# A change to a kernel

A Trainium2 kernel in raw Bass. Each change is traced through the code before it is run; then its result is given, and at the end why.

## The inputs

From the reference program:

~~~python
D_MODEL = 1024
BATCH = 1
SEQ = 256
DEPTH = 2
HEAD_DIM = 64
ROPE_THETA = 10000.0
EPS = 1e-6
Q_BLOCK = 128
A_HEADS = 4
MOBA_BLOCK = 256
MOBA_TOPK = 3
B_HEADS = 8
B_KV_HEADS = 2
WINDOW = 128
C_HEADS = 4
C_HALF = HEAD_DIM // 2
N_BRANCH = 3
D_FF = 2816
CONV_W = 3
A_W = A_HEADS * HEAD_DIM
B_QW = B_HEADS * HEAD_DIM
B_KVW = B_KV_HEADS * HEAD_DIM
C_W = C_HEADS * HEAD_DIM
IN_SIZES = (A_W, A_W, A_W, B_QW, B_KVW, B_KVW, C_W, C_W, C_W, N_BRANCH * D_MODEL)
IN_COLS = sum(IN_SIZES)
SPLIT_POINTS = tuple(np.cumsum(IN_SIZES)[:-1].tolist())
RWKV_HEADS = 8
RWKV_HEAD_DIM = 64
RWKV_WIDTH = RWKV_HEADS * RWKV_HEAD_DIM
DECAY_LORA = 64
AAA_LORA = 64
GATE_LORA = 128
RWKV_GN_EPS = 64e-5
RWKV_COLS = 3 * RWKV_WIDTH + DECAY_LORA + AAA_LORA + GATE_LORA
CONF_WIDTH = 256
CONF_CONV_WIDTH = 31
CONF_COLS = 2 * CONF_WIDTH
SHORT_WIDTH = 256
SHORT_CONV_WIDTH = 3
SHORT_COLS = 3 * SHORT_WIDTH
N_BRANCHES = 3
GATE_COLS = N_BRANCHES * D_MODEL
N_EXPERTS = 8
TOP_K = 2
def setup_inputs(seed=0):
    out = dict(first_inputs(seed))
    for name, value in second_inputs(seed + 1).items():
        if name != "x":
            out[name + "_2"] = value
    return out
def setup_inputs(seed=0):
    import zlib
    import numpy as np
    out = dict(_drawn_inputs(seed))
    spreads = {}
    factors = {'qn_a': 7.883,
     'kn_a': 8.0,
     'qn_b': 8.0,
     'kn_b': 8.0,
     'sinks': 7.046,
     'qn_c': 3.396,
     'kn_c': 3.256,
     'subln': 3.274,
     'conv_b': 4.725,
     'rwkv_w2_2': 8.0,
     'rwkv_a0_2': 5.546,
     'rwkv_k_k_2': 43.535,
     'rwkv_k_a_2': 7.489,
     'rwkv_ln_g_2': 30.483,
     'rwkv_ln_b_2': 29.517,
     'conf_dw_b_2': 5.206,
     'conf_ln_g_2': 21.696,
     'conf_ln_b_2': 23.408}
    for name, (base, spread) in spreads.items():
        noise = np.random.default_rng([zlib.crc32(name.encode()), seed]).standard_normal(out[name].shape)
        drawn = base * np.exp(spread * noise) if base else spread * noise
        out[name] = __import__('jax').numpy.asarray(drawn.astype(out[name].dtype))
    for name, factor in factors.items():
        out[name] = (out[name] * factor).astype(out[name].dtype)
    return out
~~~

## The kernel

This version passes the check below. Parts that the changes do not touch are left out, as marked.

~~~python
from contextlib import ExitStack
import numpy as np
import concourse.bass as bass
from concourse import mybir
F32 = mybir.dt.float32
F32R = mybir.dt.float32r
ALU = mybir.AluOpType
ACT = mybir.ActivationFunctionType
AX = mybir.AxisListType
P = 128
SEQ = 256
TB = SEQ // P
D = 1024
KT = D // P
# ... lines 15 to 19 left out
UNIT = 2048
# ... lines 21 to 30 left out
N_IN1 = 21
N_PROJ = 4
N_OUT = 4
LAYER1 = N_IN1 + N_PROJ + N_OUT + 3 * FJ
N_IN2 = 24
# ... lines 36 to 40 left out
MOE_0 = MIX2_1 + MIX2
N_UNITS = MOE_0 + N_EXP * FFN
RING = 4
# ... lines 44 to 61 left out
BRANCHES = {"b1": [(c, b) for c in range(4) for b in (0, 1)] + [(c, 2) for c in range(4)],
# ... lines 63 to 66 left out
        self.at = [i % early if i < turnover else (i - turnover) % late for i in range(FFN)]
# ... lines 68 to 84 left out
HOME = homes()
# ... lines 86 to 90 left out
        self.at, self.size = {}, 0
    def add(self, name, width):
        self.at[name] = (self.size, width)
# ... lines 94 to 114 left out
class Steps:
# ... lines 116 to 118 left out
    def done(self, *key):
        self.now += 1
        self.steps[key] = (self.kind, self.now - self.start)
        return self.sem, 1
    def _value(self, kind, n, lag=0):
        if kind == "once":
            return n
        base, per = self.known.get("base", 1), self.known.get("per", 1)
        if kind == "turn":
            return self.where["turn"] * per + (base - lag * per + n)
        return self.where["turns"] * per + (base + n)
    def of(self, *key):
        return self.sem, self._value(*(self.steps.get(key) or self.known.get(key, ("once", 1))))
# ... lines 132 to 137 left out
    def enter(self):
        self.kind, self.start = "turn", self.now
        self.steps["base"] = self.now
# ... lines 141 to 146 left out
def emit(nc, known, stream, par_d, cst_d, rows_d, x_d, out_d, n_stages):
    ctx = ExitStack()
    with ctx:
# ... lines 150 to 154 left out
        ring = sb("ring", RING * UNIT)
        ring_at = nc.sbuf_base - 4 * RING * UNIT
        par = sb("par", PAR.size)
        cst = sb("cst", CST.size)
        norm_rows = sb("norm_rows", 2 * D)
        group_rows = sb("group_rows", 2 * 512)
        xres = sb("xres", TB * D)
        xT = sb("xT", KT * SEQ)
        xT_at = nc.sbuf_base - 4 * KT * SEQ
# ... lines 164 to 169 stand in the diff
        z_at = nc.sbuf_base - 4 * 21504
        def rounded(name, at, width, base=None):
            return nc.alloc_sbuf_tensor_at(name, [P, width], F32R, offset=(z_at if base is None else base) + 4 * at)[:, :]
        w_hi, w_lo = rounded("w_hi", 0, SPLIT * UNIT), rounded("w_lo", SPLIT * UNIT, SPLIT * UNIT)
        x_hi, x_lo = (rounded(n, a, KT * SEQ).rearrange("p (k n) -> p k n", k=KT)
                      for n, a in (("x_hi", 13440), ("x_lo", 15488)))
        h_hi, h_lo = (rounded(n, a, 1024).rearrange("p (b c n) -> p b c n", b=2, c=2)
                      for n, a in (("h_hi", 17536), ("h_lo", 18560)))
        w_hi_3, w_lo_3 = rounded("w_hi_3", 17408, UNIT), rounded("w_lo_3", 17408 + UNIT, UNIT)
        in_hi = rounded("in_hi", 17408, 2 * UNIT)
        ring_lo = rounded("ring_lo", 0, RING * UNIT, ring_at)
        x1_hi, x1_lo = (rounded(n, a, KT * SEQ, base).rearrange("p (k n) -> p k n", k=KT)
# ... lines 182 to 187 stand in the diff
            return w[:, (n % SPLIT) * UNIT:(n % SPLIT + 1) * UNIT]
        banks = [ctx.enter_context(nc.psum_tensor(f"bank{i}", [P, 512], F32))[:, :] for i in range(8)]
        def pr(name, i=0, n=1):
            a, _ = PAR.at[name]
# ... lines 192 to 203 left out
        T = steps("matmul_done")
        A = steps("scalar_done")
        V = steps("vector_done")
# ... lines 207 to 214 left out
        s_slot = [ctx.enter_context(nc.semaphore(f"slot{i}_loaded")) for i in range(RING + 2)]
        s_moe_slot = [ctx.enter_context(nc.semaphore(f"moe_slot{i}_loaded")) for i in range(MOE_RING)]
        block = ctx.enter_context(nc.Block())
        def home(h):
            return ring[:, h * UNIT:(h + 1) * UNIT] if h < RING else Z[:, 13312 + (h - RING) * UNIT:13312 + (h - RING + 1) * UNIT]
# ... lines 220 to 226 stand in the diff
            b = MOE_SLOT.at[i]
            return home(b) if b < RING else (yT, xT)[b - RING]
        def moe_loaded(i, e):
            b = MOE_SLOT.at[i]
            return s_moe_slot[b], e * (16 * MOE_SLOT.uses[b]) + 16 * MOE_SLOT.nth(i)
        def moe_part(w, i):
            b = MOE_PART.at[i]
            if b < SPLIT:
                return w[:, b * UNIT:(b + 1) * UNIT]
# ... lines 236 to 244 left out
        JOBS = []
# ... lines 246 to 255 left out
        PAIR_OF = {c + j: i for i, (c, m) in enumerate(QK_PAIRS) for j in range(m)}
        FIRST_STEP, VB_AT = 9, 7
        def attention_schedule():
# ... lines 259 to 271 left out
            for k in range(N_IN1):
# ... lines 273 to 319 left out
        gk = gates.rearrange("p (k n) -> p k n", k=24)
# ... lines 321 to 353 left out
        state = Z[:, 20480:20992].rearrange("p (t n) -> p t n", n=P)
# ... lines 355 to 375 left out
        def _(sp):
# ... lines 377 to 383 left out
            n_main = {1: LAYER1, 2: 2 * LAYER1, 3: FFN_0 + FFN, 4: MOE_0}[n_stages]
            ffn_starts = [l * LAYER1 + N_IN1 + N_PROJ + N_OUT for l in range(DEPTH)] + [FFN_0]
            for u in range(n_main):
                if HOME[u] in HOME[:u]:
                    user = max(w for w in range(u) if HOME[w] == HOME[u])
                    split = any(f <= user < f + FFN for f in ffn_starts)
                    sp.wait_ge(*(V.of("lo", user) if split else T.of("unit", user)))
                if HOME[u] >= RING:
                    l = u // LAYER1 if u < MIX2_0 else int(u >= MIX2_1)
                    sp.wait_ge(*(T.of("sumsq", l, len(QK_PAIRS) - 1) if u < MIX2_0 else T.of("o", l, 3)))
                sp.dma_start(slot(u), stream[u]).then_inc(s_slot[HOME[u]], 16)
# ... lines 395 to 397 left out
                if u == N_IN1:
                    for to, src, w, x, sem in sizes:
                        sp.dma_start(to[:, x:], src[:, x:]).then_inc(sem, 16)
            if n_stages == 4:
                def load(i, expert):
                    sp.dma_start(moe_slot(i), stream[expert * FFN + (MOE_0 + i)]).then_inc(s_moe_slot[MOE_SLOT.at[i]], 16)
                def first_free(i):
# ... lines 405 to 411 stand in the diff
                        user = MOE_SLOT.last_user(i)
                        if user >= 2:
                            sp.wait_ge(*V.of("moe_lo", user))
                        elif peeled:
                            sp.wait_ge(*(V.of("first_lo", user) if user >= 0 else first_free(i)))
# ... lines 417 to 442 left out
        def _(pe):
            mm = nc.tensor.matmul
            def turn_block(src, tag, l, tb, ready, free=None):
                pe.wait_ge(*ready)
                for k in range(KT):
                    if free and k % 2 == 0:
                        pe.wait_ge(*free(k))
# ... lines 450 to 453 left out
            def first_unit(src, tag, l, ready, cleared, u, w, x, ahead, weights=None):
# ... lines 455 to 458 left out
                if ahead:
                    pe.wait_ge(*V.of("lo", u))
# ... lines 461 to 464 left out
                if not ahead and not weights:
                    pe.wait_ge(*V.of("lo", u))
                product(0, range(ahead, KT))
                product(1, range(KT)).then_inc(*T.done("unit", u))
# ... lines 469 to 475 left out
            def features(bank, w, c, ks):
                wv = w.rearrange("p (k n) -> p k n", k=KT)
# ... lines 478 to 489 left out
            def tokens_split(bank, w, x, blocks=(0, 1), ready=None, ks=range(KT), weights=None):
                r = None
                for tb in blocks:
                    for k in ks:
# ... lines 494 to 497 left out
                        for a, b in ((0, 0), (0, 1), (1, 0)):
                            r = mm(bank[:, tb * SEQ:(tb + 1) * SEQ], x[b][:, k, tb * P:(tb + 1) * P],
                                   w[a][:, k * 256:(k + 1) * 256], start=(k == 0 and a == b), stop=(k == KT - 1 and a == 1))
# ... lines 501 to 517 left out
            def project(l, blk, splits, u0, last_ready, bank_free=None):
                k_at = [0, splits[0], splits[0] + splits[1]]
                unit_of = [(0, 1, 2, 3), (2, 3, 0, 1)][blk == "b2"]
                here = set()
                late = BRANCHES[blk][-1][1]
                for n, (c, b) in enumerate(BRANCHES[blk]):
                    bank = banks[4 + n % 4]
                    if n >= 4:
                        pe.wait_ge(*V.of("merged", blk, l, n - 4))
# ... lines 527 to 530 left out
                    for half in range(2):
                        for k in range(k_at[b], k_at[b] + splits[b]):
                            u = u0 + unit_of[k // 2]
                            if u not in here:
                                pe.wait_ge(*loaded(u))
                                here.add(u)
                            wv = slot(u).rearrange("p (c n) -> p c n", c=2)
                            col = (2 * c + half) * P
                            r = mm(bank[:, half * SEQ:(half + 1) * SEQ], wv[:, k % 2, col:col + P], yk[:, k, :],
                                   start=(k == k_at[b]), stop=(k == k_at[b] + splits[b] - 1))
                    r.then_inc(*T.done("branch", blk, l, n))
                    for k in range(k_at[b], k_at[b] + splits[b]):
                        T.same(("unit", u0 + unit_of[k // 2]), ("branch", blk, l, n))
            def project_out(l, blk, u0):
                at = 8 * BRANCHES[blk][0][1]
                steps = [(n, c, tb, half) for n in range(2) for c in range(2) for tb in range(TB) for half in range(2)]
                steps += [(n, c, tb, half) for tb in range(TB) for half in range(2) for n in (2, 3) for c in range(2)]
# ... lines 548 to 558 stand in the diff
                        r.then_inc(*T.done("rows", blk, l, tb, half))
                T.same(("rows", blk, l, 1, 1), ("unit", u))
            def block1(l):
                u0 = l * LAYER1
                if l == 0:
                    pe.wait_ge(s_head, 32)
                first_unit(wides["b1"], "b1", l, [V.of("normed", "b1", l, tb) for tb in range(TB)],
                           V.of("x_out", "f1", l - 1, 1) if l else None, u0, (first_hi, slot_lo(u0)), (x1_hi, x1_lo),
                           6 if l else 0, None if l else lambda k: V.of("lo_quarter", 0, 0, k // 2))
                def half(n, c):
# ... lines 569 to 571 left out
                    if c == 0:
                        pe.wait_ge(*V.of("lo", u))
# ... lines 574 to 576 left out
                    r = product(banks[4 + n % 2], (in_half(n), slot_lo(u)), (x1_hi, x1_lo), (c,))
                    if c:
                        r.then_inc(*T.done("unit", u))
                    if (n, c) == (1, 1):
                        turn_first("b1", l)
                for kind, n in SCHED:
# ... lines 583 to 600 left out
                    elif kind == "score":
                        br, h, ot, ob, qt, kt, base, kk_, vc = JOBS[n]
# ... lines 603 to 605 left out
                        q = qk[base:base + kk_, qt * SEQ:(qt + 1) * SEQ]
                        k = qk[base:base + kk_, kt * SEQ:(kt + 1) * SEQ]
# ... lines 608 to 618 left out
                    elif kind == "value" and JOBS[n][0] != "c0":
                        br, h, ot, ob, qt, kt, base, kk_, vc = JOBS[n]
# ... lines 621 to 634 left out
                pe.wait_ge(*A.of("in1", l, N_IN1 - 1))
                pe.wait_ge(*A.of("y", l, 5))
                project(l, "b1", (2, 4, 2), u0 + N_IN1, lambda: pe.wait_ge(*V.of("cnormed", l)))
# ... lines 638 to 641 left out
                for (kind, j), n in FFN_UNIT.items():
# ... lines 643 to 645 left out
                    pe.wait_ge(*V.of("lo", u))
# ... lines 647 to 653 left out
                    r.then_inc(*T.done("unit", u))
# ... lines 655 to 666 left out
            def swiglu():
                first_unit(xr, "f2", 0, [V.of("x1", 0, tb) for tb in range(TB)], V.of("lnres", "ln1", 0, 1), FFN_0, *ffn_parts(0), KT)
                for (kind, j), n in FFN_UNIT.items():
# ... lines 670 to 672 left out
                    pe.wait_ge(*V.of("lo", u))
# ... lines 674 to 680 left out
                    r.then_inc(*T.done("unit", u))
# ... lines 682 to 686 left out
            def rwkv(l, fill, conformer):
# ... lines 688 to 729 left out
                for p in range(TB):
                    if p:
                        pe.wait_ge(*A.of("o", l, 1))
                        pe.wait_ge(*V.of("state", l, 1))
# ... lines 734 to 787 left out
                    for cc in range(2):
# ... lines 789 to 794 left out
                        if c:
                            pe.wait_ge(*V.of("state", l, c - 1))
# ... lines 797 to 832 left out
            def mixer(l, u0):
# ... lines 834 to 839 left out
                def quarter(n, q):
                    u = u0 + n
                    if q == 0:
                        pe.wait_ge(*loaded(u))
                        pe.wait_ge(*(V.of("shift", l, n - 4) if n - 4 < 7 else A.of("in2", l, n - 4)))
                    r = features(banks[4 + n % 4], slot(u), q // 2, range(4 * (q % 2), 4 * (q % 2) + 4))
                    if q == 3:
                        r.then_inc(*T.done("unit", u))
                for n in range(1, 7):
                    pe.wait_ge(*V.of("lo", u0 + n))
                    if n == 2:
                        pe.wait_ge(*A.of("xT", "b2", l))
                        pe.wait_ge(*V.of("xT", "b2", l))
                    if n >= 4:
                        pe.wait_ge(*V.of("shift", l, n - 4))
                    features_split(banks[4 + n % 4], (part(mix_hi, n), slot_lo(u0 + n)), (x_hi, x_lo))\
                        .then_inc(*T.done("unit", u0 + n))
# ... lines 857 to 885 left out
                project(l, "b2", (4, 2, 2), u0 + N_IN2, turn_rwkv, lambda n: pe.wait_ge(*A.of("in2", l, N_IN2 - 4 + n)))
# ... lines 887 to 895 left out
            if n_stages == 4:
# ... lines 897 to 903 left out
                r.then_inc(*T.done("router"))
# ... lines 905 to 1008 left out
        def _(sc):
            act_ = nc.scalar.activation
            def xT_out(tag, l, gain):
                for k in (0, 1, 4, 5):
                    sc.wait_ge(*T.of("turned", tag, l, 1, k | 1))
                    src = turn_bank(k)[:, (k % 2) * SEQ:(k % 2 + 1) * SEQ]
                    act_(xk[:, k, :], src, ACT.Copy, scale=pr(gain, k) if gain else 1.0)\
                        .then_inc(*A.done("xT", tag, l))
            def x_hi_out(tag, l, tb, gain, dst=x_hi, ks=range(KT)):
                for k in ks:
# ... lines 1019 to 1021 left out
                    src = turn_bank(k).rearrange("p (c n) -> p c n", c=2)[:, :, at]
                    if gain:
                        act_(dst[:, k, at], src[:, k % 2, :], ACT.Copy, scale=pr(gain, k)).then_inc(*A.done("x_hi", tag, l, tb, k))
                    elif k % 2:
                        act_(dst[:, k - 1:k + 1, at], src, ACT.Copy).then_inc(*A.done("x_hi", tag, l, tb, k))
# ... lines 1027 to 1032 stand in the diff
                    sc.wait_ge(*T.of("unit", f0 + n - SPLIT))
                act_(part(w_hi, n), slot(f0 + n), ACT.Copy).then_inc(*A.done("hi", f0 + n))
            def with_splits(tag, l, f0, evacuate):
                for n, step in enumerate(ffn_order()):
                    if n + 2 < FFN:
# ... lines 1038 to 1051 left out
            def block1(l):
                u0 = l * LAYER1
                def split(n):
                    if n < N_IN1:
                        sc.wait_ge(*loaded(u0 + n))
                        if n >= 3:
                            sc.wait_ge(*T.of("unit", u0 + n - 2))
                        act_(in_half(n) if n else first_hi, slot(u0 + n), ACT.Copy).then_inc(*A.done("hi", u0 + n))
                if l:
                    sc.wait_ge(*T.of("unit", u0 - SPLIT))
                    split(0)
                    sc.wait_ge(*T.of("unit", u0 - 2))
                    split(1)
                    for tb, half in ((0, 0), (0, 1), (1, 0)):
                        rms_sum("b1", l, tb, half, V.of("x_out", "f1", l - 1, tb, half))
                    x_hi_out("b1", l, 0, f"attn_norm{l}", x1_hi, range(2))
                    rms_sum("b1", l, 1, 1, V.of("x_out", "f1", l - 1, 1, 1))
                    x_hi_out("b1", l, 0, f"attn_norm{l}", x1_hi, range(2, KT))
                    x_hi_out("b1", l, 1, f"attn_norm{l}", x1_hi)
                else:
                    for tb in range(TB):
                        for half in range(2):
                            rms_sum("b1", l, tb, half, (s_x[tb], 16))
                    sc.wait_ge(s_head, 32)
                    x_hi_out("b1", l, 0, f"attn_norm{l}", x1_hi)
                    sc.wait_ge(*loaded(u0))
                    for q in range(4):
                        at = slice(q * 512, (q + 1) * 512)
                        act_(first_hi[:, at], slot(u0)[:, at], ACT.Copy).then_inc(*A.done("hi", u0, q))
                    x_hi_out("b1", l, 1, f"attn_norm{l}", x1_hi)
                    split(1)
                def unit(n):
                    u = u0 + n
                    bank = banks[4 + n % 2] if n else banks[2]
                    sc.wait_ge(*(T.of("unit", u) if n else T.of("first", "b1", l)))
                    if n == 0 and l:
                        sc.wait_ge(*V.of("merged", "b1", l - 1, 11))
# ... lines 1089 to 1092 left out
                    elif n == 5:
                        act_(qk[:, 8 * SEQ:9 * SEQ], bank[:, 0:SEQ], ACT.Copy).then_inc(*A.done("q8", l))
                        act_(squares[:, 8 * SEQ:9 * SEQ], bank[:, 0:SEQ], ACT.Square).then_inc(*A.done("square", l, 8))
                        act_(msk[:, 0, 0:SEQ], bank[:, SEQ:2 * SEQ], ACT.Copy).then_inc(*A.done("in1", l, n))
                    elif n < 9:
                        c = QK_TILES[2 * n]
                        act_(squares[:, c * SEQ:(c + 2) * SEQ], bank, ACT.Square).then_inc(*A.done("square", l, c + 1))
                        act_(qk[:, c * SEQ:(c + 2) * SEQ], bank, ACT.Copy).then_inc(*A.done("in1", l, n))
# ... lines 1101 to 1103 left out
                for kind, n in SCHED:
                    if kind == "half" and n % 2 == 0 and n:
                        split(n // 2 + 1)
                        if n == 2:
                            tokens_out("b1", l, u0)
                        else:
                            for m in ((0, 1) if n == 4 else (n // 2 - 1,)):
                                unit(m)
# ... lines 1112 to 1118 left out
                    if kind == "vb":
                        sc.wait_ge(*T.of("vb", l))
                        act_(vtm[:, :, 256:384], banks[3][:, 0:SEQ].rearrange("p (b n) -> p b n", b=TB), ACT.Copy)\
# ... lines 1122 to 1126 left out
                    if kind == "score":
# ... lines 1128 to 1136 left out
                        for i, s in enumerate((slice(0, 128), slice(128, 384))):
# ... lines 1138 to 1143 left out
                    elif kind == "turn" and br != "c0":
# ... lines 1145 to 1148 left out
                        act_(probT[:, n % 2, :], banks[2][:, 0:384], ACT.Copy).then_inc(*A.done("probT", l, n))
                    elif kind == "value" and br != "c0" and JOBS[n][3] == 64:
                        ot = JOBS[n][2]
                        sc.wait_ge(*T.of("value", l, n))
                        act_(yk[:, ot, :], banks[3][:, 0:SEQ], ACT.Copy).then_inc(*A.done("y", l, ot))
                unit(N_IN1 - 1)
                for i in range(2):
                    sc.wait_ge(*A.of("y", l, 6 + i))
# ... lines 1157 to 1162 stand in the diff
                    rms_sum("f1", l, tb, half, V.of("x_out", "b1", l, tb, half))
                x_hi_out("f1", l, 0, f"mlp_norm{l}", ks=range(2))
                rms_sum("f1", l, 1, 1, V.of("x_out", "b1", l, 1, 1))
                x_hi_out("f1", l, 0, f"mlp_norm{l}", ks=range(2, KT))
                x_hi_out("f1", l, 1, f"mlp_norm{l}")
                def evacuate(kind, j):
# ... lines 1169 to 1175 left out
                    if j == 0:
                        sc.wait_ge(*T.of("unit", u0 + N_IN1 + N_PROJ + N_OUT - 1))
# ... lines 1178 to 1185 left out
                with_splits("f1", l, u0 + N_IN1 + N_PROJ + N_OUT, evacuate)
# ... lines 1187 to 1199 left out
            def layer_norm_and_hi(tag, l, to, to_l):
# ... lines 1201 to 1206 left out
                x_hi_out(to, to_l, 0, None, ks=range(4, KT))
                x_hi_out(to, to_l, 1, None)
            def mixer(l, u0):
# ... lines 1210 to 1212 left out
                def split(n):
                    sc.wait_ge(*loaded(u0 + n))
                    if n >= SPLIT:
                        sc.wait_ge(*T.of("unit", u0 + n - SPLIT))
                    act_(part(mix_hi, n), slot(u0 + n), ACT.Copy).then_inc(*A.done("hi", u0 + n))
                for n in range(2):
                    sc.wait_ge(*T.of("unit", u0 - SPLIT + n))
# ... lines 1220 to 1225 left out
                sc.wait_ge(*V.of("x_lo", "b2", l, 1, KT - 1))
                xT_out("b2", l, None)
                def unit(n):
# ... lines 1229 to 1231 left out
                    sc.wait_ge(*(T.of("unit", u) if n else T.of("first", "b2", l)))
                    if n == 0 and l:
                        sc.wait_ge(*T.of("unit", FFN_0 + FFN - 1))
# ... lines 1235 to 1242 left out
                    elif n < 12:
                        dst = conf[:, 0:2, :] if n == 7 else short[:, 2 * (n - 9):2 * (n - 9) + 2, :]
                        act_(dst, bv, ACT.Copy).then_inc(*A.done("in2", l, n))
                    else:
                        act_(gk[:, 2 * (n - 12):2 * (n - 12) + 2, :], bv, ACT.Sigmoid).then_inc(*A.done("in2", l, n))
# ... lines 1248 to 1256 left out
                fill = Filler(lambda n, q: None, unit)
# ... lines 1258 to 1277 left out
                for n, x in enumerate((2, 2, 0, 0, 1, 1)):
                    sc.wait_ge(*T.of("tm", l, n))
                    act_(tm[:, x, n % 2, :], banks[2 + n % 2], ACT.Copy).then_inc(*A.done("tm", l, n))
                fill(START_FILL[3])
                for p in range(TB):
                    fill(GRAM_FILL)
                    for lv in range(5):
                        for g in range(2):
# ... lines 1286 to 1288 left out
                            act_(lev[:, hs, :], got, ACT.Copy).then_inc(*A.done("lev", l, p, lv, g))
# ... lines 1290 to 1302 left out
                    for cc in range(2):
                        c = 2 * p + cc
                        ch = slice(64 * cc, 64 * cc + 64)
                        sc.wait_ge(*T.of("x", l, c))
                        act_(xs[ch, :], banks[0][ch, :], ACT.Copy).then_inc(*A.done("xs", l, c))
                        fill(sum(CHUNK_FILL[:2]))
                        sc.wait_ge(*T.of("o", l, c))
# ... lines 1310 to 1319 stand in the diff
                        ffn_split(FFN_0, n)
                if l == 0:
                    layer_norm_and_hi("ln1", 0, "f2", 0)
                else:
                    for tb in range(TB):
# ... lines 1325 to 1332 left out
            if n_stages == 4:
                mixer(1, MIX2_1)
                for i in range(2):
                    sc.wait_ge(*moe_loaded(i, 0))
                    act_(moe_part(w_hi, i), moe_slot(i), ACT.Copy).then_inc(*A.done("first_hi", i))
# ... lines 1338 to 1341 left out
                for i in range(2):
                    sc.wait_ge(*T.of("gather0", i))
                    act_(flat(xe_hi[:, 4 * i:4 * i + 4, :]), banks[2 + i], ACT.Copy).then_inc(*A.done("xe0", i))
                def y_high(half, key):
                    act_(y_hi[:, half * 512:(half + 1) * 512], banks[half], ACT.Copy, scale=sm("slot_weight", 1)).then_inc(*key)
                def turn(n, peeled):
                    where["turn"] = n
                    order = moe_order()
                    def hT(j):
# ... lines 1351 to 1355 left out
                        act_(hT_hi[:, j % 2, :], banks[6][:, 0:256], ACT.Copy).then_inc(*A.done("hT", j))
                    for half in range(2):
                        if peeled:
                            act_(y_hi[:, half:half + 1], ct("ones", 0, 1), ACT.Copy).then_inc(*A.done("y", half))
# ... lines 1360 to 1363 left out
                    for i in range(2, FFN + 2):
# ... lines 1365 to 1371 left out
                        act_(moe_part(w_hi, at), moe_slot(at), ACT.Copy).then_inc(*A.done("moe_hi", at))
                        kind, j = order[i - 2]
                        if kind == "far":
# ... lines 1375 to 1382 left out
                            if j == 9:
                                sc.wait_ge(*T.of("pickT"))
                                sc.wait_ge(*V.of("y", 1))
                                act_(pickw_sum, banks[7][:, 0:256], ACT.Copy, accum_out=sm("slot_weight", 1))\
                                    .then_inc(*A.done("slot_weight"))
                        if (kind, j) == ("down", FJ - 3):
                            for x in range(2):
                                sc.wait_ge(*T.of("gather", x))
                                act_(flat(xe_hi[:, 4 * x:4 * x + 4, :]), banks[2 + x], ACT.Copy).then_inc(*A.done("xe", x))
# ... lines 1392 to 1406 left out
        def _(ve):
# ... lines 1408 to 1418 left out
            def x_lo_out(tag, l, tb, gain, hi=x_hi, lo=x_lo, ks=range(KT)):
                for k in ks:
# ... lines 1421 to 1424 left out
                    if gain:
                        v.scalar_tensor_tensor(out=lo[:, k, at], in0=src[:, k % 2, :], scalar=pr(gain, k),
                                               in1=hi[:, k, at].bitcast(F32), op0=ALU.mult, op1=ALU.subtract)\
                            .then_inc(*V.done("x_lo", tag, l, tb, k))
                    elif k % 2 == 0:
                        v.tensor_tensor(lo[:, k:k + 2, at], src, hi[:, k:k + 2, at].bitcast(F32), ALU.subtract)\
# ... lines 1431 to 1436 stand in the diff
                    ve.wait_ge(*T.of("unit", f0 + n - SPLIT))
                v.tensor_tensor(part(w_lo, n), slot(f0 + n), part(w_hi, n).bitcast(F32), ALU.subtract)\
                    .then_inc(*V.done("lo", f0 + n))
            def with_splits(f0, evacuate):
                for n, step in enumerate(ffn_order()):
# ... lines 1442 to 1445 left out
            def hidden_parts(h, j, key):
# ... lines 1447 to 1451 left out
                v.tensor_tensor(flat(h_lo[:, j % 2, :, :]), h, flat(h_hi[:, j % 2, :, :]).bitcast(F32), ALU.subtract)\
# ... lines 1453 to 1466 left out
            def residual(tag, l, tb, half):
                ve.wait_ge(*T.of("rows", tag, l, tb, half))
                d = xr[:, tb, half * 512:(half + 1) * 512]
                v.scalar_tensor_tensor(out=d, in0=banks[2 * tb + half], scalar=0.5 if tag == "b1" else 1.0, in1=d,
# ... lines 1471 to 1473 left out
            def rms_norm(tag, l, source, gain, hi, lo, between):
# ... lines 1475 to 1482 left out
                if tag == "b1":
# ... lines 1484 to 1486 left out
                x_lo_out(tag, l, 0, gain, hi, lo, range(2))
# ... lines 1488 to 1495 left out
            def merge(blk, l, ns=range(12)):
                first = BRANCHES[blk][0][1]
                for n in ns:
                    c, b = BRANCHES[blk][n]
                    into, g = (flat(gk[:, 8 * x + 2 * c:8 * x + 2 * c + 2, :]) for x in (first, b))
                    ve.wait_ge(*T.of("branch", blk, l, n))
                    if blk == "b1":
                        ve.wait_ge(*A.of("in1", l, N_IN1 - 1))
                        v.scalar_tensor_tensor(out=g, in0=g, scalar=1.0, in1=banks[4 + n % 4], op0=ALU.add, op1=ALU.mult)\
                            .then_inc(*V.done("merged", blk, l, n))
                    else:
                        v.tensor_tensor(g, g, banks[4 + n % 4], ALU.mult).then_inc(*V.done("merged", blk, l, n))
                    own()
                    if b != first:
                        v.tensor_tensor(into, into, g, ALU.add).then_inc(*V.done("merged", blk, l, n))
                        own()
            def block1(l):
# ... lines 1513 to 1517 left out
                def split(n):
                    if n < N_IN1:
                        u = u0 + n
                        ve.wait_ge(*A.of("hi", u))
                        hi = in_half(n) if n else first_hi
                        v.tensor_tensor(slot_lo(u), slot(u), hi.bitcast(F32), ALU.subtract).then_inc(*V.done("lo", u))
# ... lines 1524 to 1585 left out
                for kind, n in SCHED:
# ... lines 1587 to 1602 left out
                    if kind == "score":
# ... lines 1604 to 1609 left out
                        for i, s in enumerate((slice(0, 128), slice(128, 384))):
# ... lines 1611 to 1619 left out
                    elif kind == "norm":
# ... lines 1621 to 1631 left out
                        for i, s in enumerate((slice(0, 128), slice(128, 384))):
# ... lines 1633 to 1640 left out
                ve.wait_ge(*A.of("crms", l))
                v.reciprocal(rs[:, 0, :], rs[:, 0, :]).then_inc(*V.done("crstd", l))
                own()
                for i in range(2):
                    ve.wait_ge(*A.of("csquare", l, i))
# ... lines 1646 to 1652 stand in the diff
                def evacuate(kind, j):
                    if kind == "down":
                        return
                    dst, c0 = (cg, 0) if kind == "gate" else (cv, 22)
                    ve.wait_ge(*A.of("tap2", kind, l, j))
# ... lines 1658 to 1671 left out
                with_splits(u0 + N_IN1 + N_PROJ + N_OUT, evacuate)
# ... lines 1673 to 1681 left out
            def layer_norm(tag, l, out_key, ready, add, lo=None):
# ... lines 1683 to 1736 left out
            def mixer(l, u0):
# ... lines 1738 to 1745 left out
                def split(n):
                    u = u0 + n
                    ve.wait_ge(*A.of("hi", u))
                    v.tensor_tensor(slot_lo(u), slot(u), part(mix_hi, n).bitcast(F32), ALU.subtract).then_inc(*V.done("lo", u))
# ... lines 1750 to 1791 left out
                v.tensor_tensor(flat(a_), flat(kk), flat(t2), ALU.mult).then_inc(*V.done("at", l))
# ... lines 1793 to 1842 left out
                def group_norm_start(tb):
# ... lines 1844 to 1851 left out
                    v.tensor_tensor(og, og, grow(mean, [P, 8, HD], 2), ALU.subtract).then_inc(*V.done("gcent", l))
# ... lines 1853 to 1893 left out
                for p in range(TB):
# ... lines 1895 to 1911 left out
                    for lv in range(5):
# ... lines 1913 to 1924 left out
                        if p == 1:
# ... lines 1926 to 1929 left out
                            if lv == 2:
                                ve.wait_ge(*T.of("confmean", l))
                                v.tensor_tensor(ctmp, ctmp, grow(conf_bank[:, 0:SEQ], [P, 2, SEQ], 1), ALU.subtract)\
# ... lines 1933 to 1940 left out
                    for cc in range(2):
# ... lines 1942 to 1946 left out
                        if c:
                            v.tensor_tensor(stmp, flat(state), banks[3], ALU.add).then_inc(*V.done("stmp", l, c))
# ... lines 1949 to 1951 left out
                        for t in range(4):
                            v.scalar_tensor_tensor(out=state[:, t, :], in0=src[:, t * P:(t + 1) * P],
                                                   scalar=ends[:, t, c:c + 1], in1=ct("ones64"), op0=ALU.mult,
                                                   op1=ALU.mult).then_inc(*V.done("state", l, c))
                        own()
                group_norm_start(1)
                for n in range(N_IN2 - 4, N_IN2):
                    ve.wait_ge(*A.of("in2", l, n))
                merge("b2", l, (0, 1))
                group_norm_end(1)
                merge("b2", l, (2, 3))
# ... lines 1963 to 1969 stand in the diff
                layer_norm("ln1", l, "x1", lambda tb, half: T.of("rows", "b2", l, tb, half), add_rows,
                           None if l else lambda tb, ks: x_lo_out("f2", 0, tb, None, ks=ks))
                if l:
                    xT_out("f2", l, None)
            for l in range(min(DEPTH, n_stages)):
# ... lines 1975 to 1978 left out
            if n_stages == 4:
                mixer(1, MIX2_1)
                for i in range(2):
                    ve.wait_ge(*A.of("first_hi", i))
                    v.tensor_tensor(moe_part(w_lo, i), moe_slot(i), moe_part(w_hi, i).bitcast(F32), ALU.subtract)\
# ... lines 1984 to 1986 left out
                ve.wait_ge(*T.of("router"))
# ... lines 1988 to 2013 left out
                wv = wt.rearrange("p (b e) -> p b e", b=TB)
                v.tensor_tensor(wv, wv, sel[:, :, 0:8], ALU.mult).then_inc(*V.done("wsel"))
                own()
                v.tensor_reduce(sm("wsum", 2), wv, AX.X, ALU.add).then_inc(*V.done("wsum"))
# ... lines 2018 to 2020 left out
                v.tensor_tensor(wgt[:, :, 0:8], wv, grow(sm("wsum", 2), [P, TB, 8], 2), ALU.mult)\
# ... lines 2022 to 2035 left out
                def xe_low(ready, key):
                    for i in range(2):
                        ve.wait_ge(*A.of(ready, i))
                        v.tensor_tensor(flat(xe_lo[:, 4 * i:4 * i + 4, :]), banks[2 + i],
                                        flat(xe_hi[:, 4 * i:4 * i + 4, :]).bitcast(F32), ALU.subtract).then_inc(*V.done(key, i))
# ... lines 2041 to 2069 left out
                def y_low(half, key):
                    at = slice(half * 512, (half + 1) * 512)
                    v.scalar_tensor_tensor(out=y_lo[:, at], in0=banks[half], scalar=sm("slot_weight", 1),
                                           in1=y_hi[:, at].bitcast(F32), op0=ALU.mult, op1=ALU.subtract).then_inc(*key)
# ... lines 2074 to 2148 left out
        def _(po):
# ... lines 2150 to 2187 left out
            def mixer(l, u0):
# ... lines 2189 to 2200 left out
                g.tensor_tensor(flat(t2), flat(t1), flat(t0), ALU.subtract).then_inc(*G.done("cumex", l))
# ... lines 2202 to 2254 left out
        half = dim // 2
# ... lines 2256 to 2304 left out
    at = [0]
# ... lines 2306 to 2374 left out
~~~

## The check

Each version is built for the chip and then run in the instruction-level simulator with its race detector on. The run must end, and the outputs must be finite and agree with the reference within bounds. A version can fail by a data race, a semaphore race, a deadlock, NaN or inf, wrong values, a read of memory that it has not written, or a refusal by the build. The simulator fills memory that was never written with NaN and refuses most reads of bytes that still belong to an earlier tile. The race detector takes semaphore waits and drains, with what follows from them, as order. Queue order serves between TensorE's matmuls and transposes, except in the row-tile case below; on another engine it does not order a compute instruction's write after an earlier compute instruction's read, whatever the distance. It also counts as data races, when nothing orders them, two engines on one PSUM bank and 32-partition quadrant, reads included; two matmuls from different row tiles of one tiling mode into one bank and quadrant; and two Pool instructions in which different Q7 cores both read or both write the same 16 partitions, the cores being counted from each operand's start partition. A wait on an engine's compute instruction covers its earlier compute instructions. Most reads of SBUF or PSUM bytes last written under another tensor's name are refused, padding included.

## Change 1, to the kernel above

~~~diff
--- before.py
+++ after.py
@@ -164,6 +164,7 @@
         gates = sb("gates", 24 * SEQ)
         gates_at = nc.sbuf_base - 4 * 24 * SEQ
         yT = sb("yT", KT * SEQ)
+        yT_at = nc.sbuf_base - 4 * KT * SEQ
         small = sb("small", 512)
         mh = sb("minus_half", 1)
         Z = sb("Z", 21504)
@@ -182,6 +183,11 @@
                         for n, a, base in (("x1_hi", 0, xT_at), ("x1_lo", 10368, None)))
         mix_hi = rounded("mix_hi", 6144, SPLIT * UNIT)
         first_hi = rounded("first_hi", 0, UNIT)
+        gates_lo = rounded("gates_lo", 0, 24 * SEQ, gates_at).rearrange("p (k n) -> p k n", k=24)
+        sum_hi = x1_hi
+        aside_lo = rounded("aside_lo", 13312, 2 * UNIT)
+        out_hi = [rounded(f"out_hi{n}", at, UNIT, base) for n, (at, base) in
+                  enumerate(((19456, None), (17408, None), (4096, None), (0, yT_at)))]
         def in_half(n):
             return in_hi[:, (n % 2) * UNIT:(n % 2 + 1) * UNIT]
         def part(w, n):
@@ -220,7 +226,8 @@
         def slot(u):
             return home(HOME[u])
         def slot_lo(u):
-            return ring_lo[:, HOME[u] * UNIT:(HOME[u] + 1) * UNIT]
+            h = HOME[u]
+            return ring_lo[:, h * UNIT:(h + 1) * UNIT] if h < RING else aside_lo[:, (h - RING) * UNIT:(h - RING + 1) * UNIT]
         def loaded(u):
             return s_slot[HOME[u]], 16 * HOME[:u + 1].count(HOME[u])
         def moe_slot(i):
@@ -405,7 +412,7 @@
                     b = MOE_SLOT.at[i]
                     if b < RING:
                         return T.of("unit", max(u for u in range(MOE_0) if HOME[u] == b))
-                    return (T.of("unit", MOE_0 - N_OUT - 1), T.of("router"))[b - RING]
+                    return (T.of("unit", MOE_0 - 1), T.of("router"))[b - RING]
                 def turn(n, peeled, expert, next_expert):
                     where["turn"] = n
                     for i in range(2, FFN + 2):
@@ -548,11 +555,13 @@
                 for n, c, tb, half in steps:
                     u = u0 + n
                     if (c, tb, half) == (0, 0, 0):
-                        pe.wait_ge(*loaded(u))
-                        pe.wait_ge(*V.of("merged", blk, l, max(i for i, (m, b) in enumerate(BRANCHES[blk]) if m == n)))
-                    wv = slot(u).rearrange("p (c n) -> p c n", c=2)
-                    r = mm(banks[2 * tb + half], gk[:, at + 2 * n + c, tb * P:(tb + 1) * P],
-                           wv[:, c, half * 512:(half + 1) * 512], start=(n == 0 and c == 0), stop=(n == 3 and c == 1))
+                        pe.wait_ge(*V.of("lo", u))
+                        pe.wait_ge(*V.of("sum_lo", blk, l, n))
+                    g = (sum_hi[:, 2 * n + c, tb * P:(tb + 1) * P], gates_lo[:, at + 2 * n + c, tb * P:(tb + 1) * P])
+                    for a, b in ((0, 0), (1, 0), (0, 1)):
+                        w = (out_hi[n], slot_lo(u))[b].rearrange("p (c n) -> p c n", c=2)
+                        r = mm(banks[2 * tb + half], g[a], w[:, c, half * 512:(half + 1) * 512],
+                               start=(n == 0 and c == 0 and a == b), stop=(n == 3 and c == 1 and b == 1))
                     if (c, tb, half) == (1, 1, 1):
                         r.then_inc(*T.done("unit", u))
                     elif (n, c) == (3, 1):
@@ -1027,6 +1036,15 @@
             def tokens_out(tag, l, u):
                 sc.wait_ge(*T.of("unit", u))
                 act_(first_tokens, banks[3], ACT.Copy).then_inc(*A.done("first_tokens", tag, l))
+            def out_split(o0, n, free):
+                sc.wait_ge(*loaded(o0 + n))
+                if free:
+                    sc.wait_ge(*free)
+                act_(out_hi[n], slot(o0 + n), ACT.Copy).then_inc(*A.done("hi", o0 + n))
+            def sum_split(blk, l, n):
+                sc.wait_ge(*V.of("merged", blk, l, 8 + n))
+                at = 8 * BRANCHES[blk][0][1] + 2 * n
+                act_(sum_hi[:, 2 * n:2 * n + 2, :], gk[:, at:at + 2, :], ACT.Copy).then_inc(*A.done("sum_hi", blk, l, n))
             def ffn_split(f0, n):
                 sc.wait_ge(*loaded(f0 + n))
                 if n >= SPLIT:
@@ -1157,6 +1175,13 @@
                     act_(sq[:, 0, i * SEQ:(i + 1) * SEQ], yk[:, 6 + i, :], ACT.Square).then_inc(*A.done("csquare", l, i))
                 sc.wait_ge(*T.of("csum", l))
                 act_(rs[:, 0, :], banks[0], ACT.Sqrt, bias=sm("rms_eps", 1), scale=1.0 / HD).then_inc(*A.done("crms", l))
+                o0 = u0 + N_IN1 + N_PROJ
+                for n in range(2):
+                    out_split(o0, n, None)
+                out_split(o0, 2, V.of("cnormed", l))
+                for n in range(4):
+                    sum_split("b1", l, n)
+                out_split(o0, 3, T.of("branch", "b1", l, 11))
                 for n in range(2):
                     ffn_split(u0 + N_IN1 + N_PROJ + N_OUT, n)
                 for tb, half in ((0, 0), (0, 1), (1, 0)):
@@ -1310,10 +1335,17 @@
                         act_(rwo[ch, p, :], banks[2][ch, :], ACT.Copy).then_inc(*A.done("o", l, c))
                         fill(CHUNK_FILL[2])
                 fill(99)
+                o0 = u0 + N_IN2 + N_PROJ
+                for n in range(2):
+                    out_split(o0, n, V.of("merged", "b2", l, 3))
                 sc.wait_ge(*T.of("rwoT", l))
                 for t in range(2):
                     act_(yk[:, 2 * t:2 * t + 2, :], banks[t].rearrange("p (b n) -> p b n", b=2), ACT.Copy)\
                         .then_inc(*A.done("rwoT", l))
+                out_split(o0, 2, V.of("merged", "b2", l, 7))
+                for n in range(4):
+                    sum_split("b2", l, n)
+                out_split(o0, 3, T.of("branch", "b2", l, 11))
                 if l == 0:
                     sc.wait_ge(*V.of("gated", l))
                     for n in range(2):
@@ -1431,6 +1463,15 @@
                             .then_inc(*V.done("x_lo", tag, l, tb, k))
                     else:
                         V.same(("x_lo", tag, l, tb, k), ("x_lo", tag, l, tb, k - 1))
+            def out_split(o0, n):
+                ve.wait_ge(*A.of("hi", o0 + n))
+                v.tensor_tensor(slot_lo(o0 + n), slot(o0 + n), out_hi[n].bitcast(F32), ALU.subtract)\
+                    .then_inc(*V.done("lo", o0 + n))
+            def sum_split(blk, l, n):
+                ve.wait_ge(*A.of("sum_hi", blk, l, n))
+                at = 8 * BRANCHES[blk][0][1] + 2 * n
+                v.tensor_tensor(gates_lo[:, at:at + 2, :], gk[:, at:at + 2, :], sum_hi[:, 2 * n:2 * n + 2, :].bitcast(F32),
+                                ALU.subtract).then_inc(*V.done("sum_lo", blk, l, n))
             def ffn_split(f0, n):
                 ve.wait_ge(*A.of("hi", f0 + n))
                 if n >= SPLIT:
@@ -1646,7 +1687,17 @@
                     v.scalar_tensor_tensor(out=yk[:, 6 + i, :], in0=yk[:, 6 + i, :], scalar=sm("sublnk", 1),
                                            in1=rs[:, 0, i * SEQ:(i + 1) * SEQ], op0=ALU.mult, op1=ALU.mult)\
                         .then_inc(*V.done("cnormed", l))
-                merge("b1", l)
+                o0 = u0 + N_IN1 + N_PROJ
+                out_split(o0, 0)
+                merge("b1", l, range(10))
+                sum_split("b1", l, 0)
+                merge("b1", l, (10, 11))
+                out_split(o0, 1)
+                sum_split("b1", l, 1)
+                sum_split("b1", l, 2)
+                out_split(o0, 2)
+                sum_split("b1", l, 3)
+                out_split(o0, 3)
                 for n in range(2):
                     ffn_split(u0 + N_IN1 + N_PROJ + N_OUT, n)
                 rms_norm("f1", l, ("b1", l), f"mlp_norm{l}", x_hi, x_lo, lambda i: None)
@@ -1963,7 +2014,19 @@
                 ve.wait_ge(*T.of("outgate", l))
                 for tb in range(TB):
                     v.tensor_tensor(rwo[:, tb, :], rwo[:, tb, :], banks[tb], ALU.mult).then_inc(*V.done("gated", l))
-                merge("b2", l, range(4, 12))
+                merge("b2", l, range(4, 8))
+                o0 = u0 + N_IN2 + N_PROJ
+                for n in range(2):
+                    out_split(o0, n)
+                merge("b2", l, (8, 9))
+                sum_split("b2", l, 0)
+                merge("b2", l, (10,))
+                sum_split("b2", l, 1)
+                merge("b2", l, (11,))
+                sum_split("b2", l, 2)
+                out_split(o0, 2)
+                sum_split("b2", l, 3)
+                out_split(o0, 3)
                 if l == 0:
                     for n in range(2):
                         ffn_split(FFN_0, n)
~~~

### Trace

1. Hunks in order.
 - Hunk 1 records `yT_at`.
 - Hunk 2 adds names over existing bytes: `gates_lo`, `sum_hi = x1_hi`, `aside_lo` at Z 13312..17408, and `out_hi[0..3]` at Z 19456, Z 17408, Z 4096 and yT.
 - Hunk 3 extends `slot_lo` to homes 4 and 5.
 - Hunk 4 moves the first MoE load into yT behind unit `MOE_0 - 1`.
 - Hunk 5 makes `project_out` a three-term split product in banks 0..3.
 - Hunks 6 and 9 add the ScalarE and VectorE `out_split` and `sum_split`.
 - Hunks 7, 8, 10 and 11 call them in `block1` and `mixer`, and break `merge` into pieces.

2. Geometry. `yT_at` is taken right after `sb("yT", KT * SEQ)`, so base minus 4*2048 is yT's start, and one UNIT of 2048 fills it. `out_hi[0]` is 19456..21504 and ends with Z. `out_hi[1]` is 17408..19456. `aside_lo` is 13312..17408, exactly the homes `Z[:, 13312 + (h - RING) * UNIT...]`. `gates_lo` has 6144 elements, as `gates` has. Nothing is newly allocated. No new view goes outside its buffer.

3. In-place splits. VectorE writes `slot_lo(u)` over the bytes of `slot(u)` element for element; `gates_lo` likewise covers `gk`. Can ScalarE still be reading the raw data? `out_split` on VectorE waits `A.of("hi", o0 + n)` and `sum_split` waits `A.of("sum_hi", blk, l, n)`, both counted on the copy that reads the raw data. The DMA's arrival reaches VectorE through ScalarE's `loaded` wait. The operands match in shape: [P, 2048] three times, or [P, 2, 256] three times, all in SBUF. Closed.

4. PE flags. The pairs are (0,0), (1,0), (0,1). `start` needs n=0, c=0 and a==b, so only the first product in a bank starts. `stop` needs n=3, c=1, b=1, the last. The PSUM page of the Trainium skill says a starting matmul clears its whole bank over the quadrants written; banks 2*tb+half are distinct, so the four open groups do not meet. The terms are hi*hi + lo*hi + hi*lo, the intended sum.

5. PE waits. The `loaded(u)` and `merged` waits go; `V.of("lo", u)` and `V.of("sum_lo", blk, l, n)` replace them. "lo" implies A "hi", which implies loaded. "sum_lo" n follows merged 8+n. First trip n=0: waits lo(o0), sum_lo 0. For n=2 and 3 the trip (c, tb, half) = (0,0,0) comes first in the second step list, so each waits before its first use. Last trip n=3, c=1, tb=1, half=1 increments "unit" o0+3, and `T.same` ties rows (1,1) to it.

6. Is 8+n the right merge? In b1 the last four entries are (c, 2), c=0..3, and `merge` adds into first branch 0 and records `merged` again after the addition. So merged 8+n is tile n's final sum. The b2 list is left out; its `merge` runs up to 11, and the old wait took the last index for each c. An order other than c = n-8 cannot be ruled out from the printed lines, though nothing suggests it.

7. Bytes of `sum_hi` (xT). In b1 the last readers are the input products on x1_hi. ScalarE passed `unit(N_IN1 - 1)`, which waits T unit u0+20, and PE issues those products before it. In b2, ScalarE passes `fill(99)` and waits merged 8+n, after branch 8+n on the PE queue. Later xT writers (`xT_out("f2")`) wait "turned", which depends on residual rows; the turns' exact place in PE order is left out.

8. Bytes of `out_hi`. In b1, 17408..21504 is `in_hi`, used until unit 20; ScalarE waited for that unit, so `None` is justified. Part 2 waits cnormed; part 3 (yT) waits branch 11, the last reader of `yk`. In b2, parts 0 and 1 wait merged 3, which VectorE reaches after `group_norm_end(1)`, so after the printed `state` writes. Part 2 waits merged 7, issued after gated. Part 3 again waits branch 11.

9. Reuse afterwards. Could `ffn_split` n=2, which has no unit wait, overwrite `out_hi[2]` at 4096..6144 while PE reads it? n=0 and 1 write only 0..4096. n=2 comes from `with_splits` after `x_hi_out`, which follows the turned rows. The x_hi bytes also cover homes 4 and 5 and have the same guard. The MoE DMA into yT now waits `T.of("unit", MOE_0 - 1)`, which is PE's last read of `out_hi[3]`, and VectorE's read precedes that through lo. Closed.

10. Could b1 deadlock? VectorE now does `out_split(o0, 0)` before any b1 merge, and branches 4..11 wait for merges 0..7. If unit o0 sat in the home of a projection unit, the load would wait for branch 6 or later and stall. `homes()` is left out. There are six homes, and four projection units plus outputs 0 and 1 make six, so a rotation over all six would give these two no projection predecessor; that is plausible, not shown. Output 2 may reuse a projection home: its load then waits at most for branch 11, which needs merged 7. VectorE runs `range(10)` before its first `sum_split`, so that chain ends.

11. b2 queues. ScalarE waits for merged 3, issued earlier on VectorE, for outputs 0 and 1, then does rwoT. VectorE merges 4..7 before its out splits. Branches 8..11 need merged 4..7 and rwoT, which ScalarE issues before `out_split(o0, 2)`. VectorE's `sum_split` 0 waits for ScalarE behind `out_split` 2, whose load needs at most branch 11; PE gets there alone. FFN splits come after every output split on both queues. No cycle shows.

12. PSUM and semaphores. No new PSUM reader is added. Banks 0 and 1 were read by the rwoT and gated steps, or bank 0 by crms; sum_lo comes after these. The home-reuse wait stays `T.of("unit", user)` for output units, and PE reads `slot_lo` before that count. Slot semaphores receive their next increment only after that.

13. Names. `out_hi`, `gates_lo`, `aside_lo` and `sum_hi` are each written under their own name before PE reads them. Gates are refilled by the in1 and in2 copies of the next block. The scratch outputs of `rms_sum` and `layer_norm` are left out; if one lay in xT, yT or these parts of Z it would meet PE's tb=1 reads.

14. Weighing: no printed line gives a fault. The riskiest new access is `out_hi[3]` over yT, closed by `T.of("branch", "b1", l, 11)` before the write and the moved MoE wait after it. Residual risks are the left-out homes and scratch placement. The forecast is a pass.

Verdict before the run: it passes the check (chance of passing: 75 in 100).

### Result

The version passed the check. It also gave the right result on a Trainium2 chip.

## Why change 1 passed

A near version failed with a data race:

~~~text
RaceCondition: Single-core race (core 0)
WRITE(out_hi0_65) without proper synchronization with prior op READ(Z) which is DVE instruction #1162, but this WRITE is only synchronized with DVE instructions through #1157.
Prior Instruction I-18261 : DVE TensorReduce wait:S[vector_done]>=1081 out=[dt.float32@small_set+367:[[512, 128], [1, 8]]] in=[dt.float32@Z_set+20992:[[21504, 128], [64, 8], [1, 64]]] op=AluOpType.add axis=AxisListType.X  update:S[vector_done]++1
[cut]
~~~

From that version to this one:

~~~diff
--- before.py
+++ after.py
@@ -1338,5 +1338,5 @@
                 o0 = u0 + N_IN2 + N_PROJ
                 for n in range(2):
-                    out_split(o0, n, V.of("state", l, 3))
+                    out_split(o0, n, V.of("merged", "b2", l, 3))
                 sc.wait_ge(*T.of("rwoT", l))
                 for t in range(2):
~~~

The easiest place to break is the ScalarE split of the first output unit in `mixer`. `out_hi[0]` is laid over Z 19456..21504, while VectorE is still using the top of Z for the group norm.

The near version guarded that ScalarE copy with `V.of("state", l, 3)`. The last `state` update comes just before `group_norm_start(1)`. The message shows a DVE TensorReduce, #1162, reading `Z_set+20992` as 8 groups of 64, that is 20992..21504, with the write to `out_hi0_65` ordered only through #1157. The reduce is likely in `group_norm_start(1)`: its body is partly left out, but its printed `[P, 8, HD]` shape fits.

This version waits `V.of("merged", "b2", l, 3)`. VectorE runs `group_norm_start(1)`, `merge("b2", l, (0, 1))`, `group_norm_end(1)` and then `merge("b2", l, (2, 3))`, so merge 3's increment comes after the reduce. The check's statement that a wait on an engine's compute instruction covers its earlier compute instructions is the deciding rule: it makes all of those Z accesses precede the copy. PE then reads `out_hi[0]` only after `V.of("lo", u)`.

The trace in hindsight. The forecast was right. Step 8 decided it, citing merged 3 after `group_norm_end(1)`, but named only "the printed `state` writes". Those occupy 20480..20992; the near version's conflicting read is at 20992..21504, after them. The trace's closing choice of `out_hi[3]` as riskiest thus missed the place that raced.

Step 9 is false in "n=0 and 1 write only 0..4096": VectorE's `ffn_split` also writes `part(w_lo, n)`, which starts at `SPLIT * UNIT`, above `out_hi[2]` if SPLIT is 3 (left out). Its "The x_hi bytes also cover homes 4 and 5" is also inexact: `x_hi` is 13440..15488, and most of home 5 lies under `x_lo`, 15488..17536, which also runs 128 elements into `out_hi[1]`.

Step 10's six-home rotation was a guess from a left-out `homes()`, and step 11 did not apply that question to b2 outputs 0 and 1. Steps 6, 7 and 13 rested on the left-out b2 order, turn placement and scratch. The pass settles these for the simulator.

To carry over. When a split buffer is laid over a scratch region, choose the wait by the last access, read or write, to any of those bytes by each engine, the copying one included, not by the last write to one part of them such as `state`.
